# A change to a kernel

A Trainium2 kernel in raw Bass. Each change is traced through the code before it is run; then its result is given, and at the end why.

## The inputs

From the reference program:

~~~python
D_MODEL = 1024
BATCH = 1
SEQ = 1024
DEPTH = 1
GLA_HEADS = 4
GLA_DK = 128
GLA_DV = 256
GLA_KEY = GLA_HEADS * GLA_DK
GLA_VAL = GLA_HEADS * GLA_DV
GLA_GATE_RANK = 16
GLA_GATE_NORM = 16.0
GLA_CHUNK = 64
LRU_WIDTH = 1344
LRU_BLOCKS = 8
LRU_BW = LRU_WIDTH // LRU_BLOCKS
LRU_CONV = 4
LRU_C = 8.0
LRU_MIN_RAD = 0.9
LRU_MAX_RAD = 0.999
D_FF = 3 * D_MODEL
FFN_CONV = 3
EPS = 1e-6
D_PROJ = 2 * GLA_KEY + 2 * GLA_VAL + GLA_GATE_RANK + 2 * LRU_WIDTH + 2 * D_MODEL
kernel_name = "hybrid_gla_rglru_convffn"
_drawn_inputs = setup_inputs
def setup_inputs(seed: int = 0) -> dict:
    key = jax.random.key(seed)
    ks = jax.random.split(key, 24)
    L = DEPTH
    def nrm(k, shape, fan_in):
        return jax.random.normal(k, shape, jnp.float32) * (fan_in ** -0.5)
    def gain(k, shape):
        return 1.0 + 0.02 * jax.random.normal(k, shape, jnp.float32)
    def small(k, shape):
        return 0.01 * jax.random.normal(k, shape, jnp.float32)
    x = jax.random.normal(ks[0], (BATCH, SEQ, D_MODEL), jnp.float32)
    rad = jax.random.uniform(ks[13], (L, LRU_WIDTH), jnp.float32, LRU_MIN_RAD, LRU_MAX_RAD)
    lru_a_param = jnp.log(jnp.expm1(-jnp.log(rad)))
    return {
        "x": x,
        "attn_norm": gain(ks[1], (L, D_MODEL)),
        "w_in": nrm(ks[2], (L, D_MODEL, D_PROJ), D_MODEL),
        "gla_wf2": nrm(ks[3], (L, GLA_GATE_RANK, GLA_KEY), GLA_GATE_RANK),
        "gla_bf2": small(ks[4], (L, GLA_KEY)),
        "gla_onorm": gain(ks[5], (L, GLA_DV)),
        "gla_wo": nrm(ks[6], (L, GLA_VAL, D_MODEL), GLA_VAL),
        "lru_conv_w": nrm(ks[7], (L, LRU_CONV, LRU_WIDTH), LRU_CONV),
        "lru_conv_b": small(ks[8], (L, LRU_WIDTH)),
        "lru_wa": nrm(ks[9], (L, LRU_BLOCKS, LRU_BW, LRU_BW), LRU_BW),
        "lru_ba": small(ks[10], (L, LRU_WIDTH)),
        "lru_wx": nrm(ks[11], (L, LRU_BLOCKS, LRU_BW, LRU_BW), LRU_BW),
        "lru_bx": small(ks[12], (L, LRU_WIDTH)),
        "lru_a_param": lru_a_param,
        "lru_wo": nrm(ks[14], (L, LRU_WIDTH, D_MODEL), LRU_WIDTH),
        "w_out": nrm(ks[15], (L, D_MODEL, D_MODEL), D_MODEL),
        "ffn_norm": gain(ks[16], (L, D_MODEL)),
        "ffn_wup": nrm(ks[17], (L, D_MODEL, 2 * D_FF), D_MODEL),
        "ffn_conv_w": nrm(ks[18], (L, FFN_CONV, 2 * D_FF), FFN_CONV),
        "ffn_conv_b": small(ks[19], (L, 2 * D_FF)),
        "ffn_wdown": nrm(ks[20], (L, D_FF, D_MODEL), D_FF),
        "final_norm": gain(ks[21], (D_MODEL,)),
    }
def setup_inputs(seed=0):
    import zlib
    import numpy as np
    out = dict(_drawn_inputs(seed))
    spreads = {}
    factors = {'attn_norm': 3.349,
     'gla_bf2': 8.0,
     'gla_onorm': 7.852,
     'lru_conv_b': 6.166,
     'lru_ba': 64.0,
     'lru_bx': 64.0,
     'ffn_norm': 11.865,
     'ffn_conv_b': 23.237,
     'final_norm': 7.532}
    for name, (base, spread) in spreads.items():
        noise = np.random.default_rng([zlib.crc32(name.encode()), seed]).standard_normal(out[name].shape)
        drawn = base * np.exp(spread * noise) if base else spread * noise
        out[name] = __import__('jax').numpy.asarray(drawn.astype(out[name].dtype))
    for name, factor in factors.items():
        out[name] = (out[name] * factor).astype(out[name].dtype)
    return out
~~~

## The kernel

This version passes the check below. Parts that the changes do not touch are left out, as marked.

~~~python
from contextlib import ExitStack
import concourse.bass as bass
from concourse import mybir
F32 = mybir.dt.float32
F32R = mybir.dt.float32r
ALU = mybir.AluOpType
ACT = mybir.ActivationFunctionType
P = 128
D = 1024
S = 1024
KD = D // P
HALF = 512
EPS = 1e-6
HEADS, DK, DV, CHUNK = 4, 128, 256, 64
RANK = 16
PAIRS = S // P
GATE_NORM = 16.0
LW = 1344
BW = LW // 8
LT = 112
LTILES = LW // LT
LGROUPS = LTILES // 3
FF = 3 * D
FT = FF // P
# ... lines 25 to 40 left out
U_YB = U_GB + KD
U_OUT = U_YB + 2 * KD
U_UP = U_OUT + 2 * KD
U_DN = U_UP + 2 * FT
U_END = U_DN + 2 * FT
A_NORM, A_BF2, A_ONORM, A_FNORM, A_FB, A_W2 = 0, 8, 12, 14, 22, 70
N_A = A_W2 + 2 * FT
N_B = 4 * FT
L_W, L_B, L_BA, L_BX, L_AP = 0, 4 * LTILES, 5 * LTILES, 6 * LTILES, 7 * LTILES
N_L = 8 * LTILES
class Unit:
# ... lines 52 to 61 left out
    def loaded(self):
# ... lines 63 to 76 left out
        self.eng, self.sem, self.base, self.n = eng, sem, 0, 0
# ... lines 78 to 88 left out
def build(nc, x, attn_norm, w_in, gla_wf2, gla_bf2, gla_onorm, gla_wo, lru_conv_w, lru_conv_b,
          lru_wa, lru_ba, lru_wx, lru_bx, lru_a_param, lru_wo, w_out, ffn_norm, ffn_wup,
          ffn_conv_w, ffn_conv_b, ffn_wdown, final_norm, out):
    ds = bass.ds
    ctx = ExitStack()
    with ctx:
        def sb(name, shape, dt=F32, scope=ctx):
            return scope.enter_context(nc.sbuf_tensor(name, shape, dt))
        def sem(name):
            return ctx.enter_context(nc.semaphore(name))
        vec_a = sb("vec_a", [P, N_A])
# ... lines 100 to 105 left out
        sp2 = sb("sp2", [LT, LTILES])
        minus_sp4 = sb("minus_sp4", [LT, LTILES])
        half_b = sb("half_b", [LT, 2 * LTILES])
        soft = sb("soft", [LT, 4, LTILES])
# ... lines 110 to 113 left out
        wf_raw = sb("wf_raw", [RANK, HEADS * DK])
# ... lines 115 to 125 left out
        rows_a = sb("rows_a", [N_A, P], scope=xs)
        rows_b = sb("rows_b", [N_B, P], scope=xs)
        rows_l = sb("rows_l", [N_L, LT], scope=xs)
# ... lines 129 to 167 left out
        hl = sb("hl", [LT, LTILES, S], scope=lru)
# ... lines 169 to 176 left out
        hl_lo = sb("hl_lo", [LT, LTILES, S], F32R, mg)
# ... lines 178 to 181 left out
        x2 = sb("x2", [P, KD, S], scope=oscope)
# ... lines 183 to 187 left out
        hid = sb("hid", [P, FT, S], scope=fscope)
        ug = sb("ug", [P, S], scope=fscope)
        uv = sb("uv", [P, S], scope=fscope)
        ad_hi = sb("ad_hi", [P, 2, HALF], F32R, fscope)
        ad_lo = sb("ad_lo", [P, 2, HALF], F32R, fscope)
# ... lines 193 to 195 left out
        hl_hi = sb("hl_hi", [LT, LTILES, S], F32R, h2)
        yb = sb("yb", [P, S], scope=h2)
        ao_hi = sb("ao_hi", [P, 2, HALF], F32R, h2)
        ao_lo = sb("ao_lo", [P, 2, HALF], F32R, h2)
# ... lines 200 to 206 left out
        final_gain = sb("final_gain", [P, D], scope=h4)
        junk = sb("junk", [P, S], scope=h4)
        h4.close()
        pp = [ctx.enter_context(nc.psum_tensor(f"pp{i}", [P, 1024], F32)) for i in range(4)]
# ... lines 211 to 213 left out
        x2_dram = nc.dram_tensor("x2_scratch", [P, KD, S], F32, kind="Internal").ap()
        w_rounded = sem("w_rounded")
        w_split = sem("w_split")
        unit_done = sem("unit_done")
# ... lines 218 to 221 left out
        rows_loaded = sem("rows_loaded")
# ... lines 223 to 248 left out
        kv_split = sem("kv_split")
        at_ready = sem("at_ready")
        at_masked = sem("at_masked")
        at_rounded = sem("at_rounded")
        at_split = sem("at_split")
        ds_ready = sem("ds_ready")
        s_cleared = sem("s_cleared")
        s_updated = sem("s_updated")
        s_rounded = sem("s_rounded")
        s_split = sem("s_split")
        o_ready = sem("o_ready")
        o_stored = sem("o_stored")
        g_tanh = sem("g_tanh")
        on_ready = sem("on_ready")
        oT_ready = sem("oT_ready")
        og_ready = sem("og_ready")
        og_rounded = sem("og_rounded")
        og_split = sem("og_split")
        m_stored = sem("m_stored")
        m_loaded = sem("m_loaded")
        m_ready = sem("m_ready")
        xc_split = sem("xc_split")
        ra_ready = sem("ra_ready")
        rx_ready = sem("rx_ready")
        ra_free = sem("ra_free")
        rx_free = sem("rx_free")
        gated = sem("gated")
        lru_act = sem("lru_act")
        lru_out = sem("lru_out")
        hl_rounded = sem("hl_rounded")
        hl_split = sem("hl_split")
        a_rounded = sem("a_rounded")
# ... lines 281 to 289 stand in the diff
        y_ready = sem("y_ready")
        out_saved = sem("out_saved")
        slots_freed, gate_slots_freed = sem("slots_freed"), sem("gate_slots_freed")
        w_loaded = [sem("w_loaded0"), sem("w_loaded1")]
        ps_free = [sem("ps_free0"), sem("ps_free1")]
        yb_free = [sem("yb_free0"), sem("yb_free1")]
        x_loaded = [sem(f"x_loaded{i}") for i in range(KD)]
        block = ctx.enter_context(nc.Block())
        def token_tile(i):
            return i // 4 * 4 + (2, 3, 0, 1)[i % 4]
        def gla_q(t, p, c):
            return t[:, p * 256 + c * P:p * 256 + (c + 1) * P]
        def gla_q_tokens(t, p):
            return t[:, p * 256:p * 256 + 384].rearrange("a (c x) -> a c x", x=192)[:, :, 0:CHUNK]
        def q_chunks(t, c):
            return t[:, 0:PAIRS * 256].rearrange("a (p x) -> a p x", x=256)[
                :, :, c * 192:c * 192 + CHUNK]
        def chunks(t, c):
            return t[:, :].rearrange("a (p x) -> a p x", x=P)[:, :, c * CHUNK:(c + 1) * CHUNK]
        def f32(ap):
            return ap.bitcast(F32)
        def cols(src, c0, n):
            return src[0].rearrange("(k p) e -> p k e", p=P)[:, :, ds(c0, n)]
        @block.sync
        def _(sp):
            for t in range(KD):
                sp.dma_start(x_in[:, t, :], x[0, t * P:(t + 1) * P, :]).then_inc(x_loaded[t], 16)
            def load(u, src, rows=P, shape=None):
                if u.const >= 2:
                    sp.wait_ge(w_split, u.done(-1))
                    sp.sem_inc(slots_freed, 1)
                else:
# ... lines 322 to 360 left out
                                     (w[cut:LT, 1, BW:2 * BW], high[0:cut, :]),
                                     (w[0:LT, 2, BW:2 * BW], high[cut:BW, :])):
                        sp.dma_start(dst, src).then_inc(w_loaded[u.slot()], 16)
            with sp.Fori(0, KD // 2) as c:
                for r in range(2):
                    load_cols(Unit(U_GB + r, 2, c), w_in, c * (2 * P) + (C_GB + r * P))
            with sp.Fori(0, KD) as c:
                for r in range(2):
                    half = lru_wo[0, r * (LW // 2):(r + 1) * (LW // 2), :]
                    load(Unit(U_YB + r, 2, c), half.rearrange("(k p) e -> p k e", p=LT)[:, :, ds(c * P, P)],
                         rows=LT, shape=(LTILES // 2, P))
            def load_rows(u0, w, nk):
                with sp.Fori(0, nk // 2) as kk:
                    for r in range(2):
                        load(Unit(u0 + r, 2, kk), w[0, ds(kk * (2 * P) + r * P, P), :])
            for half in range(2):
                load_rows(U_OUT + half * KD, w_out, KD)
            with sp.Fori(0, FT) as j:
                for r in range(2):
                    load_cols(Unit(U_UP + r, 2, j), ffn_wup, j * P + r * FF)
            for half in range(2):
                load_rows(U_DN + half * FT, ffn_wdown, FT)
        @block.gpsimd
        def _(pool):
            nc.gpsimd.memset(ident[:, :], 0.0).then_inc(setup, 1)
            nc.gpsimd.memset(causal[:, :], 1.0).then_inc(setup, 1)
            nc.gpsimd.memset(ones[:, :], 1.0).then_inc(setup, 1)
            nc.gpsimd.memset(w_raw[:, :, :], 0.0).then_inc(setup, 1)
            pool.wait_ge(setup, 4)
            nc.gpsimd.affine_select(out=ident[:, :], in_=ident[:, :], compare_op=ALU.not_equal, fill=1.0,
                                    base=0, pattern=[[-1, P]], channel_multiplier=1).then_inc(setup, 1)
            nc.gpsimd.affine_select(out=causal[:, :], in_=causal[:, :], compare_op=ALU.is_ge, fill=0.0,
# ... lines 393 to 398 stand in the diff
                wo = Unit(U_YA + 1, 2, c)
                pool.wait_ge(ps_free[wo.slot()], wo.ps(1))
                pool.dma_start(m_dram[:, ds(c, 1), :], m_a[:, ds(c, 1), :]).then_inc(m_stored, 16)
            with pool.Fori(0, LGROUPS) as g:
                for r in (6, 7):
                    u = lru_unit(g, r)
                    pool.wait_ge(w_split, u.done(-1))
                    pool.sem_inc(gate_slots_freed, 1)
                    nc.gpsimd.memset(w_raw[:, u.slot(), :], 0.0).then_inc(zeroed, 1)
            pool.wait_ge(m_stored, 16 * KD)
# ... lines 409 to 423 stand in the diff
                pool.dma_start(out[0, t * P:(t + 1) * P, :], y[:, t, :]).then_inc(out_saved, 16)
            pool.wait_ge(out_saved, 16 * KD)
        @block.scalar
# ... lines 427 to 443 stand in the diff
                    act.wait_ge(unit_done, u.done(-1))
                fn(w_hi[:, u.slot(), :], w_raw[:, u.slot(), :], ACT.Copy).then_inc(w_rounded, 1)
            def rsqrt_seed(n0, n1, nth):
                act.wait_ge(ms_ready, nth)
                order.after(fn(rs[:, n0:n1], ms[:, n0:n1], ACT.Ln))
                fn(rs[:, n0:n1], rs[:, n0:n1], ACT.Exp, scale=-0.5).then_inc(rs0_ready, 1)
            def round_transposed(dst, xr, t, nth):
                act.wait_ge(xr_ready, nth)
                fn(dst[:, :, t * P:(t + 1) * P], xr[:, t % 2, :].rearrange("p (k c) -> p k c", c=P),
                   ACT.Copy).then_inc(xr_rounded, 1)
            def norm_transposed(square, src, xn, xr, dst, base, rs_base, seed_nth, units):
                def scale(t):
                    act.wait_ge(rs_ready, rs_base + 1 + t // 4)
                    if t >= 2:
                        act.wait_ge(xT_ready, base + t - 1)
                    fn(xn[:, t % 2, :], src[:, t, :], ACT.Identity, scale=rs[:, t:t + 1]).then_inc(xn_ready, 1)
                scale(0)
                scale(1)
                for t in range(KD):
                    if t < 2:
                        square(4 + 2 * t)
                        square(5 + 2 * t)
                    round_transposed(dst, xr, t, base + t + 1)
                    if t + 2 < KD:
                        scale(t + 2)
                    if t == 1:
                        rsqrt_seed(4, 8, seed_nth)
                    if t in (2, 3) and t - 2 >= 2 - len(units):
                        round_unit(units[t - 4])
            def square1(t):
                act.wait_ge(x_loaded[t], 16)
                if t:
# ... lines 476 to 481 left out
            fn(soft[:, 0, :], vec_l[:, L_AP:N_L], ACT.Abs).then_inc(soft_abs, 1)
            act.wait_ge(soft_abs, 1)
            fn(soft[:, 0, :], soft[:, 0, :], ACT.Exp, scale=-1.0).then_inc(soft_e, 1)
            norm_transposed(square1, x_in, xn1, xr1, h_hi, 0, 0, 2, [Unit(U_F), Unit(U_QKV0)])
            def gla_gate(u, h, d):
                act.wait_ge(unit_done, (u + d).done())
                fn(sg[:, d, :], pp[(u + d).slot()][:, :], ACT.Tanh, scale=0.5).then_inc(g_tanh, 1)
            def gla_qkv(u, h, final):
                round_unit(u + 1)
                act.wait_ge(z_ready, h + 1)
                fn(g1[:, :], pp[2][:, :], ACT.Abs, bias=vec_a[:, ds(h + A_BF2, 1)]).then_inc(z_abs, 1)
                act.wait_ge(z_abs, h + 1)
                order.after(fn(g1[:, :], g1[:, :], ACT.Exp, scale=-1.0))
# ... lines 495 to 498 left out
                fn(g1[:, :], cum[:, :], ACT.Exp, scale=1.0 / GATE_NORM).then_inc(gates_ready, 1)
                fn(g2[:, :], cum[:, :], ACT.Exp, scale=-1.0 / GATE_NORM).then_inc(gates_ready, 1)
                fn(decay[:, :], cum[:, CHUNK - 1:S:CHUNK], ACT.Exp, scale=1.0 / GATE_NORM)
                act.wait_ge(bdiff_ready, h + 1)
                fn(ks[:, :], ks[:, :], ACT.Exp, scale=1.0 / GATE_NORM).then_inc(gates_ready, 1)
# ... lines 504 to 510 left out
                for d in range(2):
                    v = u + (2 + d)
                    act.wait_ge(unit_done, v.done())
# ... lines 514 to 557 left out
            with act.Fori(0, KD) as c:
                u = Unit(U_YA, 2, c)
                act.wait_ge(unit_done, u.done())
                act.wait_ge(ps_free[(u + 1).slot()], (u + 1).ps())
                fn(t_a[:, :], pp[u.slot()][:, :], ACT.Tanh, scale=0.5).then_inc(ps_free[u.slot()], 1)
# ... lines 563 to 565 left out
            def decay_terms(g, o):
                scale, minus = sp2[:, ds(g * 3 + o, 1)], minus_sp4[:, ds(g * 3 + o, 1)]
                order.after(fn(lw[:, o, :], la[:, o, :], ACT.Exp, scale=minus, bias=minus))
                order.after(fn(la[:, o, :], la[:, o, :], ACT.Tanh, scale=scale, bias=scale))
# ... lines 570 to 580 left out
            def gelu_gate(g, o):
                u = lru_unit(g, 3 + o)
                act.wait_ge(unit_done, u.done())
                fn(hl[:, ds(g * 3 + o, 1), :].rearrange("p a s -> p (a s)"),
                   pp[u.slot()][0:LT, :], ACT.Gelu_apprx_tanh).then_inc(ps_free[u.slot()], 1)
            def lru_group(g):
# ... lines 587 to 590 left out
                for o in range(3):
                    u = lru_unit(g, 6)
                    if o == 2:
                        act.wait_ge(unit_done, u.done())
# ... lines 595 to 597 left out
                    fn(la[:, o, :], pp[2][0:LT, :], ACT.Tanh, scale=0.5,
                       bias=half_b[:, ds(g * 3 + o, 1)]).then_inc(ra_free, 1)
                    act.wait_ge(rx_ready, g * 3 + (o + 1))
                    fn(lc[:, o, :], pp[3][0:LT, :], ACT.Tanh, scale=0.5,
                       bias=half_b[:, ds(g * 3 + (o + LTILES), 1)]).then_inc(rx_free, 1)
# ... lines 603 to 609 left out
            def merge_gate(u, c):
                act.wait_ge(unit_done, u.done())
                fn(t_b[:, ds(c, 1), :].rearrange("p a s -> p (a s)"), pp[u.slot()][:, :],
                   ACT.Tanh, scale=0.5).then_inc(ps_free[u.slot()], 1)
            decay_of(LGROUPS - 1, late_unit(U_GB))
            act.wait_ge(gated, LTILES)
            merge_gate(late_unit(U_GB), 0)
            merge_gate(late_unit(U_GB + 1), 1)
            act.wait_ge(lru_out, LTILES)
# ... lines 619 to 623 left out
            act.wait_ge(unit_done, U_YB)
            for k in range(LTILES):
# ... lines 626 to 633 left out
            def first_hi(raw, a_hi, u0, scale, ready):
                act.wait_ge(ready, 1)
                fn(a_hi[:, u0 % 2, :], raw[:, 0, 0:HALF], ACT.Copy, scale=scale).then_inc(a_rounded, 1)
            def contract(raw, a_hi, nk, u0, scale, ready, nth, last, square, seed_nth):
                for half in range(2):
                    def step(kk, r, more=True):
                        k = kk * 2 + r
                        u = late_unit(u0 + half * nk + r, 2, kk) if not isinstance(kk, int) else \
                            late_unit(u0 + half * nk + 2 * kk + r)
                        if half or r or not isinstance(kk, int):
                            if half == 0:
                                act.wait_ge(ready, k + 1)
                            act.wait_ge(unit_done, u.done(-1))
                            fn(a_hi[:, u.slot(), :], raw[:, ds(k, 1), half * HALF:(half + 1) * HALF].rearrange(
                                "p a s -> p (a s)"), ACT.Copy, scale=scale).then_inc(a_rounded, 1)
                        if more:
                            round_unit(u + 1)
                    if half:
                        for n in range(4):
                            step(n // 2, n % 2)
                            square(n)
                        rsqrt_seed(0, 4, seed_nth)
                    else:
                        step(0, 0)
                        step(0, 1)
                    end = nk // 2 - (1 if last and half else 0)
                    with act.Fori(1 + half, end) as kk:
                        step(kk, 0)
                        step(kk, 1)
                    if last and half:
                        step(end, 0)
                        step(end, 1, more=False)
            def square_stored(x_new, junk_, base):
                def square(i):
                    t = token_tile(i)
# ... lines 669 to 672 left out
            square2 = square_stored(x2, junk2, KD)
            first_hi(m, ao_hi, U_OUT, 0.5, m_ready)
            contract(m, ao_hi, KD, U_OUT, 0.5, m_ready, 0, False, square2, 3 + HEADS)
            norm_transposed(square2, x2, xn2, xr2, g_hi, KD, 2 + HEADS, 4 + HEADS, [ffn_unit(0) + 1])
            act.wait_ge(x2_saved, 16 * KD)
            def ffn_tile(j):
# ... lines 679 to 681 left out
                act.wait_ge(unit_done, u.done())
                if not isinstance(j, int) or j:
                    act.wait_ge(hid_ready, j)
                fn(ug[:, :], pp[u.slot()][:, :], ACT.Identity, scale=vec_a[:, ds(j + A_W2, 1)],
                   bias=vec_a[:, ds(j + A_FB, 1)]).then_inc(u_first, 1)
# ... lines 687 to 689 left out
                if isinstance(j, int) and j == FT - 1:
                    first_hi(hid, ad_hi, U_DN, 1.0, hid_ready)
                v = u + 1
                act.wait_ge(unit_done, v.done())
                fn(uv[:, :], pp[v.slot()][:, :], ACT.Identity, scale=vec_a[:, ds(j + (A_W2 + FT), 1)],
                   bias=vec_a[:, ds(j + (A_FB + FT), 1)]).then_inc(u_first, 1)
            ffn_tile(0)
            with act.Fori(1, FT - 1) as j:
                ffn_tile(j)
            ffn_tile(FT - 1)
            square3 = square_stored(y, junk, 2 * KD)
            contract(hid, ad_hi, FT, U_DN, 1.0, hid_ready, 2 * KD, True, square3, 5 + HEADS)
# ... lines 702 to 705 left out
        def _(dve):
# ... lines 707 to 717 left out
            def refine(n0, n1, nth):
                dve.wait_ge(ms_ready, nth)
                dve.wait_ge(rs0_ready, nth)
# ... lines 721 to 724 left out
                dve.wait_ge(rs_ready, nth)
            def rsqrt(n0, n1, width, sums, nth):
                mean_square(n0, n1, width, sums)
                refine(n0, n1, nth)
            def norm_transposed(xr, gain0, dst_hi, dst_lo, base, nth, units):
                gain = vec_a[:, gain0:gain0 + KD].unsqueeze(2).broadcast_to([P, KD, P])
                for t in range(KD):
# ... lines 732 to 736 left out
                    if t == 2:
                        refine(4, 8, nth)
# ... lines 739 to 747 left out
            copy(vec_a[:, :], pp[0][:, 0:N_A]).then_inc(vecs, 1)
# ... lines 749 to 751 left out
            ts(onorm_half[:, :], vec_a[:, A_ONORM:A_FNORM], 0.5, None, ALU.mult)
            ts(half_b[:, :], vec_l[:, L_BA:L_AP], 0.5, None, ALU.mult)
# ... lines 754 to 764 left out
            after(ts(z, vec_l[:, L_AP:N_L], 0.0, 2.0, ALU.max, ALU.mult))
            after(stt(sp2[:, :], poly, 4.0, z, ALU.mult, ALU.add))
            ts(minus_sp4[:, :], sp2[:, :], -2.0, None, ALU.mult)
            norm_transposed(xr1, A_NORM, h_hi, h_lo, 0, 2, [Unit(U_F), Unit(U_QKV0)])
            dve.wait_ge(setup, 12)
            dve.wait_ge(rows_loaded, 16 * 13)
            dve.wait_ge(unit_done, 1)
            after(copy(f_hi[:, :], pp[0][0:RANK, :]))
            tt(f_lo[:, :], pp[0][0:RANK, :], f32(f_hi[:, :]), ALU.subtract).then_inc(ps_free[0], 1)
            def forget_weights(h):
                part = wf_raw[:, ds(h * DK, DK)]
                after(copy(wf_hi[:, :], part))
                tt(wf_lo[:, :], part, f32(wf_hi[:, :]), ALU.subtract).then_inc(wf_ready, 1)
            def gla_qkv(u, h, final):
                bias = vec_a[:, ds(h + A_BF2, 1)]
# ... lines 780 to 799 left out
                dve.wait_ge(unit_done, u.done())
# ... lines 801 to 807 left out
                dve.wait_ge(unit_done, k.done())
# ... lines 809 to 883 left out
            with dve.Fori(0, KD) as c:
# ... lines 885 to 889 left out
                dve.wait_ge(unit_done, wo.done())
# ... lines 891 to 893 left out
            def convolve(g, r):
                u = lru_unit(g, r)
                ps = pp[u.slot()]
                def col(at):
                    return vec_l[:, ds(g * 3 + (at + r), 1)]
                dve.wait_ge(unit_done, u.done())
                if r:
                    dve.wait_ge(xc_split, g * 3 + r)
                after(ts(conv[:, :], ps[0:LT, :], col(L_W + 3 * LTILES), col(L_B), ALU.mult, ALU.add))
                after(stt(conv[:, 1:], ps[0:LT, :S - 1], col(L_W + 2 * LTILES), conv[:, 1:], ALU.mult, ALU.add))
                after(stt(conv[:, 2:], ps[0:LT, :S - 2], col(L_W + LTILES), conv[:, 2:], ALU.mult, ALU.add))
                stt(conv[:, 3:], ps[0:LT, :S - 3], col(L_W), conv[:, 3:], ALU.mult,
# ... lines 906 to 950 left out
            for k in range(LTILES):
# ... lines 952 to 954 left out
                    split_unit(late_unit(U_YB + 1))
            def branch_b(i, n, u):
                c = i * 2 + n
                dve.wait_ge(unit_done, u.done())
                stt(yb[:, :], t_b[:, ds(c, 1), :].rearrange("p a s -> p (a s)"), 1.0, pp[2 + n][:, :],
                    ALU.add, ALU.mult).then_inc(yb_free[n], 1)
                dve.wait_ge(yb_free[n], i + 1)
                merged = m[:, ds(c, 1), :].rearrange("p a s -> p (a s)")
                tt(merged, merged, yb[:, :], ALU.add).then_inc(m_ready, 1)
                dve.wait_ge(m_ready, c + 1)
            dve.wait_ge(m_loaded, 16)
            for r in range(1, 4):
                split_unit(late_unit(U_YB + r + 1))
                if r == 1:
                    branch_b(0, 0, late_unit(U_YB + 1))
            branch_b(0, 1, late_unit(U_YB + 3))
            with dve.Fori(1, KD // 2 - 1) as c:
                u = late_unit(U_YB, 4, c)
                for n in range(2):
                    split_unit(u + (2 * n + 1))
                    split_unit(u + (2 * n + 2))
                    branch_b(c, n, u + (2 * n + 1))
            def first_lo(raw, a_hi, a_lo, u0, scale, nth):
                slot = u0 % 2
                dve.wait_ge(a_rounded, nth + 1)
                stt(a_lo[:, slot, :], raw[:, 0, 0:HALF], scale, f32(a_hi[:, slot, :]), ALU.mult,
                    ALU.subtract).then_inc(a_split, 1)
            u = late_unit(U_OUT - 4)
            for n in range(2):
                split_unit(u + (2 * n + 1))
                split_unit(u + (2 * n + 2))
# ... lines 986 to 992 stand in the diff
                        slot = (u0 + r) % 2
                        dve.wait_ge(a_rounded, k + (nth + half * nk + 1))
                        stt(a_lo[:, slot, :], raw[:, ds(k, 1), half * HALF:(half + 1) * HALF].rearrange(
                            "p a s -> p (a s)"), scale, f32(a_hi[:, slot, :]), ALU.mult,
                            ALU.subtract).then_inc(a_split, 1)
                    def unit(kk, r):
                        return late_unit(u0 + half * nk + 2 * kk + r) if isinstance(kk, int) else \
                            late_unit(u0 + half * nk + r, 2, kk)
                    def store(half):
                        for i in range(4):
                            if i < 3:
                                dve.wait_ge(tile_done, 3 * (nth // KD + half) + i + 1)
                            else:
                                dve.wait_ge(unit_done, u0 + (half + 1) * nk)
                            t = token_tile(4 * half + i)
                            tt(residual[:, t, :], pp[t % 4][:, :], residual[:, t, :],
                               ALU.add).then_inc(acc_stored, 1)
                    if half:
                        split_act(0, 0)
                        store(0)
                    split_unit(unit(0, 1))
                    split_act(0, 1)
                    split_unit(unit(0, 2))
                    end = nk // 2 - (1 if last and half else 0)
                    for n in range(2, 2 * peel if half else 2):
                        split_act(n // 2, n % 2)
                        split_unit(unit(n // 2, n % 2 + 1))
                        beside(n)
                    with dve.Fori(peel if half else 1, end) as kk:
                        for r in range(2):
                            split_act(kk, r)
                            split_unit(unit(kk, r + 1))
                    if last and half:
# ... lines 1026 to 1033 stand in the diff
                if n == 3:
# ... lines 1035 to 1041 stand in the diff
                u = ffn_unit(j)
                for n, acc in ((0, ug), (1, uv)):
                    if n or not isinstance(j, int) or j:
                        split_unit(u + (n + 1))
                    if n and isinstance(j, int) and j:
                        first_lo(hid, ad_hi, ad_lo, U_DN, 1.0, 2 * KD)
                    ps = pp[(u + n).slot()]
                    dve.wait_ge(u_first, j * 2 + (n + 1))
                    after(stt(acc[:, 1:], ps[:, :S - 1], vec_b[:, ds(j + (2 + n) * FT, 1)], acc[:, 1:],
                              ALU.mult, ALU.add))
                    stt(acc[:, 2:], ps[:, :S - 2], vec_b[:, ds(j + n * FT, 1)], acc[:, 2:],
                        ALU.mult, ALU.add).then_inc(ps_free[(u + n).slot()], 1)
                dve.wait_ge(ps_free[(u + 1).slot()], (u + 1).ps(1))
                dve.wait_ge(u_gelu, j + 1)
                tt(hid[:, ds(j, 1), :].rearrange("p a s -> p (a s)"), ug[:, :], uv[:, :],
                   ALU.mult).then_inc(hid_ready, 1)
            ffn_tile(0)
            with dve.Fori(1, FT - 1) as j:
                order.enter(j - 1, 2)
                ffn_tile(j)
            order.leave(FT - 2)
            ffn_tile(FT - 1)
            def beside_down(n):
                if n == 3:
                    mean_square(0, 4, D, (squared, 2 * KD + 4))
                if n == 4:
                    refine(0, 4, 5 + HEADS)
                if 5 <= n < 9:
# ... lines 1070 to 1076 stand in the diff
                after(tt(y[:, t, :], y[:, t, :], final_gain[:, :], ALU.mult))
            rsqrt(4, 8, D, (squared, 3 * KD), 6 + HEADS)
            for i in range(4, KD):
                t = token_tile(i)
                ts(y[:, t, :], y[:, t, :], rs[:, t:t + 1], None, ALU.mult).then_inc(y_ready, 1)
        @block.tensor
        def _(pe):
            mm = nc.tensor.matmul
            def split_product(dst, s_hi_, s_lo_, m_hi_, m_lo_, start, stop):
                mm(dst, s_hi_, m_hi_, start=start, stop=False)
                mm(dst, s_hi_, m_lo_, start=False, stop=False)
                return mm(dst, s_lo_, m_hi_, start=False, stop=stop)
            def weights(u, k, n=P, rows=P):
                return (w_hi[0:rows, u.slot(), k * n:(k + 1) * n], w_lo[0:rows, u.slot(), k * n:(k + 1) * n])
            def begin(u):
                pe.wait_ge(w_split, u.done())
                if not (u.i is None and u.ps() == 0):
                    pe.wait_ge(ps_free[u.slot()], u.ps())
            def project(u, a_hi, a_lo, n=P, parts=range(8), wait_k=None):
                if 0 in parts:
                    begin(u)
                for part in parts:
                    half, k0 = part // 4, 2 * (part % 4)
                    for k in (k0, k0 + 1):
                        if wait_k and half == 0:
                            pe.wait_ge(wait_k, k + 1)
                        tok = slice(half * HALF, (half + 1) * HALF)
                        last = split_product(pp[u.slot()][0:n, tok], *weights(u, k, n), a_hi[:, k, tok],
                                             a_lo[:, k, tok], k == 0, k == KD - 1)
                if 7 in parts:
                    last.then_inc(unit_done, 1)
            def norm_transposed(xn, base, free, first, second, a_hi, a_lo):
                for t in range(KD):
# ... lines 1110 to 1114 left out
                    for k in range(KD):
                        last = nc.tensor.transpose(pp[2 + t % 2][:, k * P:(k + 1) * P],
                                                   xn[:, t % 2, k * P:(k + 1) * P], ident[:, :])
                    last.then_inc(xT_ready, 1)
                    if t >= 4:
                        pe.wait_ge(xT_split, base + 4)
                        project(first[0], a_hi, a_lo, n=first[1], parts=[t - 4])
                project(second[0], a_hi, a_lo, n=second[1], parts=range(4))
                pe.wait_ge(xT_split, base + KD)
                project(first[0], a_hi, a_lo, n=first[1], parts=range(4, 8))
            pe.wait_ge(setup, 7)
            pe.wait_ge(rows_loaded, 16 * 13)
            nc.tensor.transpose(pp[0][:, 0:N_A], rows_a[:, :], ident[0:N_A, 0:N_A]).then_inc(vecs_T, 1)
            nc.tensor.transpose(pp[1][:, 0:N_B], rows_b[:, :], ident[0:N_B, 0:N_B]).then_inc(vecs_T, 1)
            nc.tensor.transpose(pp[2][0:LT, 0:N_L], rows_l[:, :], ident[0:N_L, 0:N_L]).then_inc(vecs_T, 1)
            pe.wait_ge(vecs, 3)
            norm_transposed(xn1, 0, None, (Unit(U_F), RANK), (Unit(U_QKV0), P), h_hi, h_lo)
            def gla_qkv(u, h, final):
# ... lines 1133 to 1139 left out
                for half in range(2):
                    tok = slice(half * HALF, (half + 1) * HALF)
                    last = split_product(pp[2][:, tok], wf_hi[:, :], wf_lo[:, :], f_hi[:, tok], f_lo[:, tok],
                                         True, True)
                last.then_inc(z_ready, 1)
# ... lines 1145 to 1150 left out
            def gla_final(h):
                pe.wait_ge(on_ready, h + 1)
                pe.wait_ge(s_updated, (h + 1) * (2 * PAIRS))
                for d, ps in ((0, pp[3]), (1, pp[2])):
                    for p in range(PAIRS):
                        last = nc.tensor.transpose(ps[:, p * P:(p + 1) * P], vo[:, p, d * P:(d + 1) * P], ident[:, :])
                    last.then_inc(oT_ready, 1)
            def gla_steps(u, h):
# ... lines 1159 to 1172 left out
                for p in range(PAIRS):
# ... lines 1174 to 1184 left out
                    for c in range(2):
                        last = split_product(ds_ps[:, c * DV:(c + 1) * DV], kt_hi[:, c, :], kt_lo[:, c, :],
                                             v_hi[:, p % 2, :], v_lo[:, p % 2, :], True, True)
                    last.then_inc(ds_ready, 1)
# ... lines 1189 to 1215 left out
            with pe.Fori(0, LGROUPS) as g:
# ... lines 1217 to 1220 left out
                for o in range(3):
                    tiles = range(max(0, o - 1), min(2, o + 1) + 1)
                    for u, ps, ready, free in ((wa, pp[2], ra_ready, ra_free), (wx, pp[3], rx_ready, rx_free)):
# ... lines 1224 to 1227 left out
                        for half in range(2):
                            tok = slice(half * HALF, (half + 1) * HALF)
                            for k in tiles:
                                c0 = k * 3 * LT + o * LT
                                last = split_product(
                                    ps[0:LT, tok], w_hi[0:LT, u.slot(), c0:c0 + LT], w_lo[0:LT, u.slot(), c0:c0 + LT],
                                    xc_hi[:, k, tok], xc_lo[:, k, tok], k == tiles[0], k == tiles[-1])
                        if u is wa and o == 2:
                            last.then_inc(unit_done, 1)
                        else:
                            last.then_inc(ready, 1)
                pe.wait_ge(rx_ready, g * 3 + 3)
                pe.sem_inc(unit_done, 1)
# ... lines 1241 to 1243 left out
            pe.wait_ge(rx_free, LTILES)
            with pe.Fori(0, KD // 2) as c:
                for n in range(2):
                    for r in range(2):
                        u = late_unit(U_YB + 2 * n + r, 4, c)
                        pe.wait_ge(w_split, u.done())
                        for k in range(6):
                            pe.wait_ge(hl_split, 6 * r + k + 1)
                            for half in range(2):
                                tok = slice(half * HALF, (half + 1) * HALF)
                                last = split_product(pp[2 + n][:, tok], *weights(u, k, P, LT), hl_hi[:, 6 * r + k, tok],
                                                     hl_lo[:, 6 * r + k, tok], r + k == 0, r == 1 and k == 5)
                        last.then_inc(unit_done, 1)
            def contract(a_hi, a_lo, nk, u0, nth, free):
                for half in range(2):
                    def step(kk, r, first=False, final=False):
                        u = late_unit(u0 + half * nk + 2 * kk + r) if isinstance(kk, int) else \
                            late_unit(u0 + half * nk + r, 2, kk)
                        pe.wait_ge(w_split, u.done())
                        pe.wait_ge(a_split, kk * 2 + (nth + half * nk + r + 1))
                        for i in range(4):
                            t = token_tile(i)
                            if first and half:
                                pe.wait_ge(acc_stored, nth // (2 * KD) * KD + i + 1)
                            elif first:
                                for wait in free[t]:
                                    pe.wait_ge(*wait)
                            tok = slice(t * P, (t + 1) * P)
                            for c in range(2):
                                col = slice(c * HALF, (c + 1) * HALF)
                                last = split_product(
                                    pp[t][:, col], a_hi[:, u.slot(), tok], a_lo[:, u.slot(), tok],
                                    w_hi[:, u.slot(), col], w_lo[:, u.slot(), col], first, final)
                            if i == 3:
                                last.then_inc(unit_done, 1)
                            elif final:
                                last.then_inc(tile_done, 1)
                    step(0, 0, first=True)
                    step(0, 1)
                    with pe.Fori(1, nk // 2 - 1) as kk:
                        step(kk, 0)
                        step(kk, 1)
                    step(nk // 2 - 1, 0)
                    step(nk // 2 - 1, 1, final=True)
            contract(ao_hi, ao_lo, KD, U_OUT, 0,
# ... lines 1289 to 1291 left out
            with pe.Fori(1, FT) as j:
                for n in range(2):
                    project(late_unit(U_UP + n, 2, j, apart=LGROUPS + 2 * KD), g_hi, g_lo)
            up_uses = [gb_uses(n) + FT for n in range(2)]
            contract(ad_hi, ad_lo, FT, U_DN, 2 * KD,
                     [[(ps_free[0], up_uses[0])], [(ps_free[1], up_uses[1])], [], []])
_INS = ["x", "attn_norm", "w_in", "gla_wf2", "gla_bf2", "gla_onorm", "gla_wo", "lru_conv_w", "lru_conv_b",
        "lru_wa", "lru_ba", "lru_wx", "lru_bx", "lru_a_param", "lru_wo", "w_out", "ffn_norm", "ffn_wup",
        "ffn_conv_w", "ffn_conv_b", "ffn_wdown", "final_norm"]
# ... lines 1301 to 1315 left out
~~~

## The check

Each version is built for the chip and then run in the instruction-level simulator with its race detector on. The run must end, and the outputs must be finite and agree with the reference within bounds. A version can fail by a data race, a semaphore race, a deadlock, NaN or inf, wrong values, a read of memory that it has not written, or a refusal by the build. The simulator fills memory that was never written with NaN and refuses most reads of bytes that still belong to an earlier tile. The race detector takes semaphore waits and drains, with what follows from them, as order. Queue order serves between TensorE's matmuls and transposes, except in the row-tile case below; on another engine it does not order a compute instruction's write after an earlier compute instruction's read, whatever the distance. It also counts as data races, when nothing orders them, two engines on one PSUM bank and 32-partition quadrant, reads included; two matmuls from different row tiles of one tiling mode into one bank and quadrant; and two Pool instructions in which different Q7 cores both read or both write the same 16 partitions, the cores being counted from each operand's start partition. A wait on an engine's compute instruction covers its earlier compute instructions. Most reads of SBUF or PSUM bytes last written under another tensor's name are refused, padding included.

## Change 1, to the kernel above

~~~diff
--- before.py
+++ after.py
@@ -281,9 +281,9 @@
         a_split = sem("a_split")
         tile_done = sem("tile_done")
         acc_stored = sem("acc_stored")
-        xres_loaded = sem("xres_loaded")
+        xres_loaded = [sem("xres_loaded0"), sem("xres_loaded1")]
         x2_saved = sem("x2_saved")
-        x2_loaded = sem("x2_loaded")
+        x2_loaded = [sem("x2_loaded0"), sem("x2_loaded1")]
         u_first = sem("u_first")
         u_gelu = sem("u_gelu")
         hid_ready = sem("hid_ready")
@@ -393,6 +393,17 @@
                                     base=0, pattern=[[1, P]], channel_multiplier=-1).then_inc(setup, 1)
             pool.wait_ge(setup, 6)
             nc.gpsimd.memset(causal[0:CHUNK, CHUNK:P], 0.0).then_inc(setup, 1)
+            pool.dma_start(rows_a[A_NORM:A_BF2, :], attn_norm[0].rearrange("(k p) -> k p", p=P)).then_inc(rows_loaded, 16)
+            pool.dma_start(rows_a[A_BF2:A_ONORM, :], gla_bf2[0].rearrange("(k p) -> k p", p=P)).then_inc(rows_loaded, 16)
+            pool.dma_start(rows_a[A_ONORM:A_FNORM, :], gla_onorm[0].rearrange("(k p) -> k p", p=P)).then_inc(rows_loaded, 16)
+            pool.dma_start(rows_a[A_FNORM:A_FB, :], ffn_norm[0].rearrange("(k p) -> k p", p=P)).then_inc(rows_loaded, 16)
+            pool.dma_start(rows_a[A_FB:A_W2, :], ffn_conv_b[0].rearrange("(k p) -> k p", p=P)).then_inc(rows_loaded, 16)
+            pool.dma_start(rows_a[A_W2:N_A, :], ffn_conv_w[0, 2].rearrange("(k p) -> k p", p=P)).then_inc(rows_loaded, 16)
+            pool.dma_start(rows_b[:, :], ffn_conv_w[0, 0:2].rearrange("t (k p) -> (t k) p", p=P)).then_inc(rows_loaded, 16)
+            pool.dma_start(rows_l[L_W:L_B, :], lru_conv_w[0].rearrange("t (k p) -> (t k) p", p=LT)).then_inc(rows_loaded, 16)
+            for at, v in ((L_B, lru_conv_b), (L_BA, lru_ba), (L_BX, lru_bx), (L_AP, lru_a_param)):
+                pool.dma_start(rows_l[at:at + LTILES, :], v[0].rearrange("(k p) -> k p", p=LT)).then_inc(rows_loaded, 16)
+            pool.dma_start(wf_raw[:, :], gla_wf2[0]).then_inc(rows_loaded, 16)
             for t in (at_raw[:, :], f32(q_hi[:, :]), f32(q_lo[:, :]), f32(kt_hi[:, :, :]), f32(kt_lo[:, :, :])):
                 nc.gpsimd.memset(t, 0.0).then_inc(setup, 1)
             with pool.Fori(0, KD) as c:
@@ -409,15 +420,22 @@
             pool.wait_ge(lru_out, LTILES)
             pool.dma_start(m[:, :, :], m_dram[:, :, :]).then_inc(m_loaded, 16)
             pool.wait_ge(m_ready, KD)
-            pool.dma_start(x2[:, :, :], x[0].rearrange("(t p) d -> p t d", p=P)).then_inc(xres_loaded, 16)
+            for i in range(KD):
+                t = token_tile(i)
+                if i:
+                    pool.wait_ge(unit_done, U_OUT + i)
+                pool.dma_start(x2[:, t, :], x[0, t * P:(t + 1) * P, :]).then_inc(xres_loaded[i // 4], 16)
             for i in range(KD):
                 t = token_tile(i)
                 pool.wait_ge(acc_stored, i + 1)
                 pool.dma_start(x2_dram[:, t, :], x2[:, t, :]).then_inc(x2_saved, 16)
             pool.wait_ge(x2_saved, 16 * KD)
             pool.wait_ge(unit_done, U_DN)
-            pool.dma_start(y[:, :, :], x2_dram[:, :, :]).then_inc(x2_loaded, 16)
-            pool.dma_start(final_gain[:, :], final_norm.partition_broadcast(P)).then_inc(x2_loaded, 16)
+            pool.dma_start(final_gain[:, :], final_norm.partition_broadcast(P)).then_inc(x2_loaded[0], 16)
+            for i in range(KD):
+                t = token_tile(i)
+                pool.wait_ge(unit_done, U_DN + 3 * i)
+                pool.dma_start(y[:, t, :], x2_dram[:, t, :]).then_inc(x2_loaded[i // 4], 16)
             for i in range(KD):
                 t = token_tile(i)
                 pool.wait_ge(y_ready, i + 1)
@@ -427,17 +445,6 @@
         def _(act):
             order = Order(act, act_order)
             fn = nc.scalar.activation
-            act.dma_start(rows_a[A_NORM:A_BF2, :], attn_norm[0].rearrange("(k p) -> k p", p=P)).then_inc(rows_loaded, 16)
-            act.dma_start(rows_a[A_BF2:A_ONORM, :], gla_bf2[0].rearrange("(k p) -> k p", p=P)).then_inc(rows_loaded, 16)
-            act.dma_start(rows_a[A_ONORM:A_FNORM, :], gla_onorm[0].rearrange("(k p) -> k p", p=P)).then_inc(rows_loaded, 16)
-            act.dma_start(rows_a[A_FNORM:A_FB, :], ffn_norm[0].rearrange("(k p) -> k p", p=P)).then_inc(rows_loaded, 16)
-            act.dma_start(rows_a[A_FB:A_W2, :], ffn_conv_b[0].rearrange("(k p) -> k p", p=P)).then_inc(rows_loaded, 16)
-            act.dma_start(rows_a[A_W2:N_A, :], ffn_conv_w[0, 2].rearrange("(k p) -> k p", p=P)).then_inc(rows_loaded, 16)
-            act.dma_start(rows_b[:, :], ffn_conv_w[0, 0:2].rearrange("t (k p) -> (t k) p", p=P)).then_inc(rows_loaded, 16)
-            act.dma_start(rows_l[L_W:L_B, :], lru_conv_w[0].rearrange("t (k p) -> (t k) p", p=LT)).then_inc(rows_loaded, 16)
-            for at, v in ((L_B, lru_conv_b), (L_BA, lru_ba), (L_BX, lru_bx), (L_AP, lru_a_param)):
-                act.dma_start(rows_l[at:at + LTILES, :], v[0].rearrange("(k p) -> k p", p=LT)).then_inc(rows_loaded, 16)
-            act.dma_start(wf_raw[:, :], gla_wf2[0]).then_inc(rows_loaded, 16)
             def round_unit(u):
                 act.wait_ge(w_loaded[u.slot()], u.loaded())
                 if u.const >= 2:
@@ -986,7 +993,7 @@
                 if n:
                     first_lo(m, ao_hi, ao_lo, U_OUT, 0.5, 0)
                 branch_b(KD // 2 - 1, n, u + (2 * n + 1))
-            def contract(raw, a_hi, a_lo, nk, u0, scale, nth, last, residual, stored, peel, beside):
+            def contract(raw, a_hi, a_lo, nk, u0, scale, nth, last, residual, loaded, peel, beside):
                 for half in range(2):
                     def split_act(kk, r):
                         k = kk * 2 + r
@@ -1026,8 +1033,7 @@
                         split_act(end, 0)
                         split_unit(unit(end, 1))
                         split_act(end, 1)
-                    if not half:
-                        dve.wait_ge(*stored)
+                    dve.wait_ge(loaded[half][0], 16 * loaded[half][1])
                 store(1)
                 dve.wait_ge(acc_stored, nth // (2 * KD) * KD + KD)
             def beside_out(n):
@@ -1035,7 +1041,8 @@
                     mean_square(0, 4, D, (squared, KD + 4))
                 if n == 4:
                     refine(0, 4, 3 + HEADS)
-            contract(m, ao_hi, ao_lo, KD, U_OUT, 0.5, 0, False, x2, (xres_loaded, 16), 3, beside_out)
+            contract(m, ao_hi, ao_lo, KD, U_OUT, 0.5, 0, False, x2,
+                     [(xres_loaded[0], 4), (xres_loaded[1], 4)], 3, beside_out)
             norm_transposed(xr2, A_FNORM, g_hi, g_lo, KD, 4 + HEADS, [ffn_unit(0) + 1])
             dve.wait_ge(x2_saved, 16 * KD)
             def ffn_tile(j):
@@ -1070,7 +1077,8 @@
                     t = token_tile(n - 5)
                     stt(y[:, t, :], y[:, t, :], rs[:, t:t + 1], final_gain[:, :], ALU.mult,
                         ALU.mult).then_inc(y_ready, 1)
-            contract(hid, ad_hi, ad_lo, FT, U_DN, 1.0, 2 * KD, True, y, (x2_loaded, 32), 5, beside_down)
+            contract(hid, ad_hi, ad_lo, FT, U_DN, 1.0, 2 * KD, True, y,
+                     [(x2_loaded[0], 5), (x2_loaded[1], 4)], 5, beside_down)
             for i in range(4, KD):
                 t = token_tile(i)
                 dve.wait_ge(squared, 2 * KD + i + 1)
~~~

### Trace

**Step 1. The diff, hunk by hunk.**
- Semaphores: `xres_loaded` and `x2_loaded` become lists of two.
- Pool, start: thirteen DMAs into `rows_a`, `rows_b`, `rows_l` and `wf_raw` are added on `rows_loaded`, after the `causal` memset and before the five `setup` memsets.
- Pool, residual: one DMA into `x2` becomes eight, paced by `unit_done`, incrementing `xres_loaded[i // 4]`.
- Pool, second residual: `final_gain` is loaded first, then `y` in eight tiles paced by `U_DN + 3 * i`, on `x2_loaded[i // 4]`.
- Activation: the thirteen DMAs are removed.
- Vector `contract`: the wait `stored` becomes `loaded[half]`, taken in both halves; the two calls pass new pairs.

**Step 2. Semaphore names.** Do any uses of the old scalar names remain? The old pool increments and the old arguments `(xres_loaded, 16)` and `(x2_loaded, 32)` are all replaced. The new ones index 0 and 1, since `i // 4` is 0 for i = 0..3 and 1 for 4..7. The kernel draws on the 256 semaphores on the core (the Trainium skill's overview), of which some are reserved. The printed region of names holds about 80, and the left-out runs near it are 4 and 26 lines; two more do not approach the limit if those lines hold one name each.

**Step 3. The moved row loads.** Six go to `rows_a`, one to `rows_b`, one to `rows_l[L_W:L_B]`, four in the loop and one to `wf_raw`: 6 + 1 + 1 + 4 + 1 = 13. Readers wait with `pe.wait_ge(rows_loaded, 16 * 13)` and `dve.wait_ge(rows_loaded, 16 * 13)`. The total is 208 only when all thirteen have landed, so mixed completion cannot satisfy them early.

Shapes: `rows_a[14:22]` takes 8 rows of 128 from `ffn_norm`, `rows_a[22:70]` takes 48 from a 6144-wide bias, and `rows_a[70:118]` takes 48. `rows_b` has N_B = 96 rows for two taps of 48. `rows_l` has 48 rows of 112 for four taps of 12, then 12 rows four times. `wf_raw` is [16, 512]. All are F32 on both sides, plain copies between DRAM and SBUF, which the skill's DMA page allows from GpSimd.

**Step 4. Neighbours of these DMAs on the pool.** Could they race with the later memsets of `at_raw`, `q_hi`, `q_lo`, `kt_hi`, `kt_lo`? The rows carry scope `xs`. Before the change the activation queue issued the same writes with nothing ordering them against these memsets, so overlap would already have been a detected race. The move adds no access to other bytes. The earlier memsets touch `ident`, `causal`, `ones` and `w_raw`, equally unordered with the rows before.

Could the removal on the activation engine take an ordering away? A DMA's issue there gave no completion order; only `rows_loaded` did. Its increments and wait totals are intact.

Do the `setup` waits still resolve? `pe.wait_ge(setup, 7)` is met by four memsets, two selects and the causal memset, all before the DMAs. `dve.wait_ge(setup, 12)` needs the five memsets afterwards. The pool takes no semaphore wait among the DMAs, so 12 arrives.

**Step 5. First residual load.** For i = 0..7 the tiles are 2, 3, 0, 1, 6, 7, 4, 5. Waits: none extra for i = 0, then `U_OUT + 1` up to `U_OUT + 7`. All follow `pool.wait_ge(m_ready, KD)`, the wait that guarded the old whole-tensor write. Hence every new write is ordered at least as late against former owners of those bytes.

Does any new write come too late for its reader? Half 0 of `contract` ends with `dve.wait_ge(xres_loaded[0], 64)`. Its four DMAs cover tiles 2, 3, 0, 1. `store(0)` uses `token_tile(0..3)`, the same set. Half 1 waits `xres_loaded[1]` for 64, covering 6, 7, 4, 5, before `store(1)`, which uses `token_tile(4..7)`. The wait sits in the `half` loop after the Fori and, in the last contraction, after the peeled end. It precedes `store(1)` in both.

**Step 6. Can this pacing deadlock?** `xres_loaded[0]` needs `unit_done` = U_OUT + 3 for issue. At the Vector wait after half 0, Vector has split activations 0..7 and units through `unit(3, 2)`, the next half's first. So PE can finish all eight units of half 0, reaching U_OUT + 8. The last pool pacing wait is U_OUT + 7, within half 0. None depends on `acc_stored`. After that the pool saves tile i at `acc_stored` i + 1, and PE's half 1 first step waits for stores that Vector can now make. No cycle closes.

**Step 7. Loads in flight during stores.** While `store(0)` updates tiles 2, 3, 0, 1, the DMAs for 6, 7, 4, 5 may be landing. These are disjoint slices of `x2`. Does anyone touch `x2` tiles 4..7 earlier? `mean_square(0, 4, ...)` and `refine(0, 4, ...)` work on statistics, and the squares of half 1 are `square(n)` for n < 4, with t = `token_tile(n)` in 0..3. The save DMA of tile 6 waits `acc_stored` 5, made by Vector after its `xres_loaded[1]` wait. That closes write-before-read through the semaphore, as the DMA page demands.

**Step 8. Second residual load.** `x2_dram` is read after `pool.wait_ge(x2_saved, 16 * KD)`, 128, all saves landed. The pool then waits `unit_done` U_DN, as before, ahead of both `final_gain` and `y`; swapping those two exposes no earlier write. i = 0 repeats U_DN, i = 3 waits U_DN + 9, i = 7 waits U_DN + 21. Half 0 has FT = 24 units, so all are issued by U_DN + 21.

Counts: `x2_loaded[0]` gets `final_gain` plus tiles 2, 3, 0, 1, that is 5 × 16 = 80, and the wait is `16 * 5`. `x2_loaded[1]` gets 64, wait 64. Neither can be met without every contributor.

**Step 9. Readers of `y` and `final_gain`.** `store(0)` adds into tiles 2, 3, 0, 1 after the 80 wait. `beside_down` reads `final_gain` and y tiles 2, 3, 0, 1 for n = 5..8 in half 1, later in Vector order than the 80 wait. `store(1)` follows the 64 wait. The output DMAs wait `y_ready` and come after all loads in the pool's program, so no output read touches an unloaded tile.

Deadlock again: Vector at its half 0 wait has split all 24 activations, so PE can reach U_DN + 24. The pool reaches U_DN + 21 without `acc_stored`. `acc_stored` for half 1 follows. This closes.

**Step 10. `unit_done` as a pacer.** Could its values be met by different increments? It is incremented only by PE instructions and by `pe.sem_inc(unit_done, 1)` behind `rx_ready`, earlier in the LRU groups. In the contractions each unit increments once, at i == 3. PE completes matmuls in order, so the values U_OUT + i and U_DN + 3i are unambiguous.

**Step 11. Weighing.** No fault follows from the printed lines. The riskiest new access is the set of `y` tile writes beside Vector's `store(0)`; disjoint tiles and `dve.wait_ge(loaded[half][0], 16 * loaded[half][1])`, with totals 80 and 64, close it. The scopes' addresses are partly left out, but every new write keeps its former guard. The forecast is that the version passes.

Verdict before the run: it passes the check (chance of passing: 91 in 100).

### Result

The version passed the check.

## Why change 1 passed

A near version failed with a semaphore race:

~~~text
SemaphoreRace: DVE (I-3337) waits for semaphore $169 xres_loaded >= 64, which can be met by Pool (I-552) (incremented it to 16), Pool (I-554) (incremented it to 32), Pool (I-556) (incremented it to 48), Pool (I-558) (incremented it to 64) and also by Pool (I-560) (incremented it to 80), Pool (I-562) (incremented it to 96), Pool (I-564) (incremented it to 112), Pool (I-566) (incremented it to 128): on hardware the wait may pass after either.
~~~

From that version to this one:

~~~diff
--- before.py
+++ after.py
@@ -282,7 +282,7 @@
         tile_done = sem("tile_done")
         acc_stored = sem("acc_stored")
-        xres_loaded = sem("xres_loaded")
+        xres_loaded = [sem("xres_loaded0"), sem("xres_loaded1")]
         x2_saved = sem("x2_saved")
-        x2_loaded = sem("x2_loaded")
+        x2_loaded = [sem("x2_loaded0"), sem("x2_loaded1")]
         u_first = sem("u_first")
         u_gelu = sem("u_gelu")
@@ -425,5 +425,5 @@
                 if i:
                     pool.wait_ge(unit_done, U_OUT + i)
-                pool.dma_start(x2[:, t, :], x[0, t * P:(t + 1) * P, :]).then_inc(xres_loaded, 16)
+                pool.dma_start(x2[:, t, :], x[0, t * P:(t + 1) * P, :]).then_inc(xres_loaded[i // 4], 16)
             for i in range(KD):
                 t = token_tile(i)
@@ -432,9 +432,9 @@
             pool.wait_ge(x2_saved, 16 * KD)
             pool.wait_ge(unit_done, U_DN)
-            pool.dma_start(final_gain[:, :], final_norm.partition_broadcast(P)).then_inc(x2_loaded, 16)
+            pool.dma_start(final_gain[:, :], final_norm.partition_broadcast(P)).then_inc(x2_loaded[0], 16)
             for i in range(KD):
                 t = token_tile(i)
                 pool.wait_ge(unit_done, U_DN + 3 * i)
-                pool.dma_start(y[:, t, :], x2_dram[:, t, :]).then_inc(x2_loaded, 16)
+                pool.dma_start(y[:, t, :], x2_dram[:, t, :]).then_inc(x2_loaded[i // 4], 16)
             for i in range(KD):
                 t = token_tile(i)
@@ -994,5 +994,5 @@
                     first_lo(m, ao_hi, ao_lo, U_OUT, 0.5, 0)
                 branch_b(KD // 2 - 1, n, u + (2 * n + 1))
-            def contract(raw, a_hi, a_lo, nk, u0, scale, nth, last, residual, stored, peel, beside):
+            def contract(raw, a_hi, a_lo, nk, u0, scale, nth, last, residual, loaded, peel, beside):
                 for half in range(2):
                     def split_act(kk, r):
@@ -1034,5 +1034,5 @@
                         split_unit(unit(end, 1))
                         split_act(end, 1)
-                    dve.wait_ge(stored[0], stored[1] + 16 * KD // 2 * (half + 1))
+                    dve.wait_ge(loaded[half][0], 16 * loaded[half][1])
                 store(1)
                 dve.wait_ge(acc_stored, nth // (2 * KD) * KD + KD)
@@ -1042,5 +1042,6 @@
                 if n == 4:
                     refine(0, 4, 3 + HEADS)
-            contract(m, ao_hi, ao_lo, KD, U_OUT, 0.5, 0, False, x2, (xres_loaded, 0), 3, beside_out)
+            contract(m, ao_hi, ao_lo, KD, U_OUT, 0.5, 0, False, x2,
+                     [(xres_loaded[0], 4), (xres_loaded[1], 4)], 3, beside_out)
             norm_transposed(xr2, A_FNORM, g_hi, g_lo, KD, 4 + HEADS, [ffn_unit(0) + 1])
             dve.wait_ge(x2_saved, 16 * KD)
@@ -1077,5 +1078,6 @@
                     stt(y[:, t, :], y[:, t, :], rs[:, t:t + 1], final_gain[:, :], ALU.mult,
                         ALU.mult).then_inc(y_ready, 1)
-            contract(hid, ad_hi, ad_lo, FT, U_DN, 1.0, 2 * KD, True, y, (x2_loaded, 16), 5, beside_down)
+            contract(hid, ad_hi, ad_lo, FT, U_DN, 1.0, 2 * KD, True, y,
+                     [(x2_loaded[0], 5), (x2_loaded[1], 4)], 5, beside_down)
             for i in range(4, KD):
                 t = token_tile(i)
~~~

The easiest place to break is the first-half wait in Vector's `contract`. It must cover tiles 2, 3, 0, 1 while DMAs for 6, 7, 4, 5 may already be in flight: Pool issues the last at `unit_done` `U_OUT + 7`, which PE can reach before `store(0)`.

In the near version all eight DMAs raised one `xres_loaded`, and the wait was `stored[1] + 16 * KD // 2 * (half + 1)` = 0 + 64. The message lists increments to 64 and also to 80 through 128 as able to meet it. The DMA page gives the mechanism: a DMA's increments come from up to 16 engines that finish independently, so later transfers can fill the count while an earlier tile has not landed.

Here `xres_loaded[i // 4]` gives each half its own semaphore. The waits `16 * loaded[half][1]` equal 64 and 64, the full total of each, so no other DMA can contribute.

`x2_loaded` had the same form, with 16 + 64 = 80 of a final 144. It is now 80 on `x2_loaded[0]`, `final_gain` included, and 64 on `x2_loaded[1]`. The message does not name that second wait; its failure was not run. The deciding rule comes from the message and the DMA page. The former kernel waited once for the total of each semaphore, 16 and 32.

The trace in hindsight. The forecast was right. Steps 5 and 8 decided it: each wait equals the full total of its own semaphore, "Neither can be met without every contributor"; the near run confirms that this is the risk. Steps 6 and 9 rightly let Pool's pacing finish within half 0.

Step 2 is false: "about 80" names in the printed region. The count is 63 before the change and 65 after; the limit is still not near if the left-out lines hold one each.

Step 4 rested on the unprinted placement of the `xs` rows, and step 10 on unseen lines that might raise `unit_done`. The simulator pass settles this there, with deadlock and overlap; it says nothing about a chip.

To carry over. When one bulk DMA is split into several that are waited on in groups, check that every increment a wait does not count is ordered after that wait or after the increments it counts; where a later DMA's increment is ordered after neither, give each group its own semaphore.
